# A change to a kernel

A Trainium2 kernel in raw Bass. Each change is traced through the code before it is run; then its result is given, and at the end why.

## The inputs

From the reference program:

~~~python
D_MODEL = 1024
BATCH = 1
SEQ = 256
DEPTH = 2
CHUNK = 64
Q_BLOCK = 128
RMS_EPS = 1e-6
D_FF = 2816
POOL_WINDOWS = (2, 4, 8, 16)
POOL_GROUP = D_MODEL // 8
POOL_WIDTH = POOL_GROUP * len(POOL_WINDOWS)
FOX_HEADS = 8
FOX_HEAD_DIM = D_MODEL // (2 * FOX_HEADS)
FOX_WIDTH = FOX_HEADS * FOX_HEAD_DIM
AB_IN = POOL_WIDTH + 3 * FOX_WIDTH + FOX_HEADS
AB_MIX = POOL_WIDTH + FOX_WIDTH
MLA_HEADS = 16
MLA_NOPE = 64
MLA_ROPE = 32
MLA_V = 64
MLA_Q_LORA = 256
MLA_KV_LORA = 128
MLA_IN = MLA_Q_LORA + MLA_KV_LORA + MLA_ROPE
ROPE_THETA = 10000.0
N_EVEN = (DEPTH + 1) // 2
N_ODD = DEPTH // 2
N_A_LAYERS = DEPTH // 2
N_B_LAYERS = DEPTH - N_A_LAYERS
EPS = 1e-6
NEG = -1e30
M_HEADS = 8
M_DV = D_MODEL // M_HEADS
M_DQK = M_DV // 2
M_CHUNK = 64
N_QH = 16
N_KVH = 4
HEAD_DIM = 64
CMP_BLOCK = 32
CMP_STRIDE = 16
CMP_HIDDEN = 256
SEL_BLOCK = 64
SEL_TOPK = 16
WINDOW = 512
Q_BLOCK_2 = 64
FORCE_SCORE = 1e4
_drawn_inputs = setup_inputs
def setup_inputs(seed=0):
    out = dict(first_inputs(seed))
    for name, value in second_inputs(seed + 1).items():
        if name != "x":
            out[name + "_2"] = value
    return out
def setup_inputs(seed=0):
    import zlib
    import numpy as np
    out = dict(_drawn_inputs(seed))
    spreads = {}
    factors = {'mla_q_norm': 6.131,
     'mla_kv_norm': 4.02,
     'ffn_norm_2': 3.245,
     'a_g_head_2': 5.45,
     'kv_norm_2': 8.0,
     'cmp_pe_2': 8.0,
     'k_norm_2': 8.0,
     'b_q_norm_2': 8.0}
    for name, (base, spread) in spreads.items():
        noise = np.random.default_rng([zlib.crc32(name.encode()), seed]).standard_normal(out[name].shape)
        drawn = base * np.exp(spread * noise) if base else spread * noise
        out[name] = __import__('jax').numpy.asarray(drawn.astype(out[name].dtype))
    for name, factor in factors.items():
        out[name] = (out[name] * factor).astype(out[name].dtype)
    return out
~~~

## The kernel

This version passes the check below. Parts that the changes do not touch are left out, as marked.

~~~python
from contextlib import ExitStack
import numpy as np
import concourse.bass as bass
from concourse import mybir
F32 = mybir.dt.float32
F32R = mybir.dt.float32r
I32 = mybir.dt.int32
ALU = mybir.AluOpType
ACT = mybir.ActivationFunctionType
AX = mybir.AxisListType
P = 128
S = 256
NT = S // P
D = 1024
KC = D // P
F = 2816
EPS = 1e-6
NEG = -1e30
FOX_H, FOX_D = 8, 64
MLA_H, NOPE, ROPE, MLA_V = 16, 64, 32, 64
QK = NOPE + ROPE
Q_LORA, KV_LORA = 256, 128
MLA_IN = Q_LORA + KV_LORA + ROPE
ML_H, ML_DK, ML_DV = 8, 64, 128
NQ, NKV, HD = 16, 4, 64
CMP_BLOCK, CMP_STRIDE, CMP_HID = 32, 16, 256
NCMP = (S - CMP_BLOCK) // CMP_STRIDE + 1
# ... lines 28 to 30 left out
ARENA = 8224
# ... lines 32 to 47 left out
        at, n = CONST[name]
# ... lines 49 to 53 left out
    for at, g in MASKS.values():
        mask = np.where(r[None, :] // g <= r[:, None] // g, 0.0, NEG)
# ... lines 56 to 69 left out
GAIN_ROWS = {}
# ... lines 71 to 80 left out
    return dict(src=src, cut=cut, half=half)
# ... lines 82 to 95 left out
    mla = [[rows(mi, 0, 4, 0, MLA_IN), rows(mi, 4, 4, 0, MLA_IN), wide(qb, 0, 1024)],
           [last_q, wide(kvb, 0, 2048), o(mo, 0)], [o(mo, 1), o(mo, 2), o(mo, 3)]]
# ... lines 98 to 104 left out
    c1 = lambda kind, half: rows(w1[kind], 8 * half, 8, 0, CMP_HID)
# ... lines 106 to 114 left out
UNITS = {"fox": 3 * FOX_H // 4, "mla": 3 * MLA_H // 4, "nsa": NKV * NSA_GROUP}
BASE = {"fox": 0, "mla": UNITS["fox"], "nsa": UNITS["fox"] + UNITS["mla"]}
class Stream:
    def __init__(self, units):
        self.first, self.blocks, self.odd = {}, [], set()
# ... lines 120 to 126 left out
        self.count, self.slot_last, self.landing, self.raw_last, self.done = {}, {}, {}, {}, {}
# ... lines 128 to 185 left out
SMALL = {"fox_f": (0, FOX_H), "ml_if": (64, 2 * ML_H), "nsa_g": (192, 3 * NQ)}
NSMALL = 192 + 8 * 48
def blocks_program(nc, W, out):
# ... lines 189 to 193 left out
    with ctx:
        def sb(name, shape, dt=F32):
            return ctx.enter_context(nc.sbuf_tensor(name, shape, dt))
        def sem(name):
            return ctx.enter_context(nc.semaphore(name))
# ... lines 199 to 203 left out
        xh = sb("xh", [P, KC, S], F32R)
        xl = sb("xl", [P, KC, S], F32R)
        mh = sb("mh", [P, KC, S], F32R)
        ml = sb("ml", [P, KC, S], F32R)
# ... lines 208 to 214 left out
        arena = sb("arena", [P, ARENA])
# ... lines 216 to 219 left out
        A = [ctx.enter_context(nc.psum_tensor(f"A{i}", [P, 512], F32)) for i in range(4)]
        G = [ctx.enter_context(nc.psum_tensor(f"G{i}", [P, 512], F32)) for i in range(2)]
        X = [ctx.enter_context(nc.psum_tensor(f"X{i}", [P, 512], F32)) for i in range(2)]
        TB = [G[0], G[1], X[0], X[1]]
        NB = [A[0], A[2], A[1], A[3]]
        GB = [[G[0], G[1]], [X[0], X[1]]]
        def cut(buf, at, *shape):
            n = int(np.prod(shape))
            flat = buf[:, at:at + n]
            if len(shape) == 1:
                return flat
            names = "abcd"[:len(shape)]
            return flat.rearrange(f"p ({' '.join(names)}) -> p {' '.join(names)}", **dict(zip(names, shape)))
# ... lines 233 to 235 left out
        ident, tri = cst("ident"), cst("tri")
        ident_r = const_r[:, 0:P]
        pick_r = const_r[:, P:P + 8]
        masks_r = {name: const_r[:, P + 8 + 5 * P * i:P + 8 + 5 * P * (i + 1)] for i, name in enumerate(MASKS)}
        def gcol(name, i):
            at = GAIN_ROWS[name][0] + i
            return gain[:, at:at + 1]
        _st = [0]
        def stat(*shape):
            at = _st[0]
            _st[0] += int(np.prod(shape))
            assert _st[0] <= 208, _st[0]
            return cut(st, at, *shape)
        yf = y[:].rearrange("p t n -> p (t n)")
        mhf, mlf = mh[:].rearrange("p c n -> p (c n)"), ml[:].rearrange("p c n -> p (c n)")
        sumsq, meansq, rstd, rstd2 = stat(2), stat(2), stat(2), stat(2)
# ... lines 252 to 258 left out
        x_landed = [sem(f"x_landed{t}") for t in range(NT)]
        masks_landed = sem("masks_landed")
        const_landed, rows_landed, small_landed, w2_landed = (sem("const_landed"), sem("rows_landed"),
                                                              sem("small_landed"), sem("w2_landed"))
        gfin_landed = sem("gfin_landed")
        gain0_landed, gain0_turned = sem("gain0_landed"), sem("gain0_turned")
        rows_turned, gain_ready = sem("rows_turned"), sem("gain_ready")
        small_hi, small_ready = sem("small_hi"), sem("small_ready")
        raw_landed = [[sem(f"raw{p}{u}_landed") for u in KINDS] for p in (0, 1)]
        hi_done = [sem(f"hi{u}_done") for u in KINDS]
        lo_done = [sem(f"lo{u}_done") for u in KINDS]
        used = [sem(f"used{u}") for u in KINDS]
        h_ready, sq_done, ms_ready, rstd_ready = sem("h_ready"), sem("sq_done"), sem("ms_ready"), sem("rstd_ready")
        turned = sem("turned")
        xhi_done, xlo_done, acc_done = sem("xhi_done"), sem("xlo_done"), sem("acc_done")
        sig_ready, gated_done, hid_done = sem("sig_ready"), sem("gated_done"), sem("hid_done")
        hid_turned, hidh_done, hidl_done = sem("hid_turned"), sem("hidh_done"), sem("hidl_done")
        stored = sem("stored")
        tlin_out, small_done, row_out = sem("tlin_out"), sem("small_done"), sem("row_out")
        small_sum, small_out = sem("small_sum"), sem("small_out")
# ... lines 279 to 286 stand in the diff
        ev = {}
        def event(name):
            if name not in ev:
                ev[name] = sem(name)
            return ev[name]
        T0 = stream.first
# ... lines 293 to 299 left out
        fox = dict(u=cut(arena, 0, 4, UP), s1=cut(arena, 1088, 4, UP), s2=cut(arena, 2176, 4, UP),
                   q=(xl[:, 0:4, :], xl[:, 4:KC, :]), q_in=cut(arena, 3264, 4, S), k_in=cut(arena, 4288, 4, S),
                   k=([x[:].rearrange("p a (b s) -> p (a b) s", b=2) for x in (hidh, hidl)],
                      [mh[:, 4:KC, :], ml[:, 4:KC, :]]),
                   v=cut(arena, 5312, NT, FOX_H, HD + 1),
                   pw=cut(arena, 6352, 4, P), diff=cut(arena, 6864, 4, S), o=cut(yf, 1024, NT, FOX_H * HD),
                   z=cut(yf, 0, 16), e=cut(yf, 16, 16), logf=cut(yf, 32, 16), nz=cut(yf, 64, 16),
                   fix=cut(yf, 512, 64), bf=stat(FOX_H))
# ... lines 308 to 314 stand in the diff
                   t1=cut(work, 0, 16, 16), t2=cut(work, 256, 16, 16), pos=stat(2), posi=stat(2))
        mls = dict(q=cut(arena, 0, 4, S), k=cut(arena, 1024, 4, S), v=cut(arena, 2048, NT, ML_H, ML_DV + 1),
                   og=cut(arena, 4112, KC, S), o=cut(arena, 6160, NT, ML_H, ML_DV + 1),
                   z=cut(yf, 0, NT, 16), F=cut(yf, 32, NT, 8), e=cut(yf, 48, NT, 8), logf=cut(yf, 64, NT, 8),
                   nz=cut(yf, 80, NT, 8), R=cut(yf, 96, NT, 8), den=cut(yf, 112, NT, 8),
                   ssq=cut(yf, 128, NT, 8), a=cut(yf, 144, NT, 8), b=cut(yf, 160, NT, 8), c=cut(yf, 176, NT, 8),
                   d=cut(yf, 192, NT, 8), m=cut(yf, 208, NT, 8), top=cut(yf, 512, 2, P + S), li=cut(yf, 1280, S),
                   bif=stat(2 * ML_H), junk=cut(work, 1792, P), sc=cut(yf, 512, 4, S))
        nsa = dict(kS=cut(arena, 0, NKV, S), kW=cut(arena, 1024, NKV, S), kC=cut(arena, 2048, NKV, CP),
# ... lines 324 to 330 left out
                   ss=cut(st, pair_at, 32), ms=cut(st, pair_at + 32, 32), rs=stat(32))
# ... lines 332 to 341 left out
        def half_views(tile, u):
# ... lines 343 to 354 left out
            if u == 2 and block in stream.odd:
                hi, lo = mhf[:, t * n:(t + 1) * n], mlf[:, t * n:(t + 1) * n]
            else:
                hi, lo = wh[:, t, u, 0:n], wl[:, t, u, 0:n]
            return (r, *(x.rearrange("p (c n) -> p c n", c=shape[0]) for x in (hi, lo)))
        def prepare_hi(tile, u, turn=None):
            if tile >= stream.tiles or not stream.real(tile, u):
                return
            r, hi, _ = half_views(tile, u)
# ... lines 364 to 368 left out
            nc.scalar.activation(hi, r, ACT.Copy).then_inc(hi_done[u], 1)
        def prepare_lo(tile, u, turn=None):
            if tile >= stream.tiles or not stream.real(tile, u):
                return
            r, hi, lo = half_views(tile, u)
            at = 0 if turn is None else turn
            nc.vector.wait_ge(hi_done[u], n_of[tile, u] + 4 * at)
            nc.vector.tensor_tensor(lo, r, hi.bitcast(F32), ALU.subtract).then_inc(lo_done[u], 1)
# ... lines 377 to 381 left out
        KV_C, KV_K = (A[2], A[3], G[0], G[1]), (G[0], G[1], A[1], A[3])
# ... lines 383 to 390 left out
                    (2, 0, "q", 2), (2, 1, "k", 0), (2, 2, "k", 2), (3, 0, "q", 3), (3, 1, "k", 1), (3, 2, "k", 3)],
            "mlstm": [(0, 0, "q", 0), (0, 1, "q", 2), (0, 2, "k", 0), (1, 0, "q", 1), (1, 1, "q", 3), (1, 2, "k", 1),
                      (2, 0, "k", 2), (3, 0, "k", 3), (4, 2, "og", 0), (5, 2, "og", 1), (6, 0, "og", 2),
                      (6, 1, "og", 4), (6, 2, "og", 6), (7, 0, "og", 3), (7, 1, "og", 5), (7, 2, "og", 7)],
# ... lines 395 to 405 stand in the diff
            "mlstm": [(2, 1, 0, 1, 0), (2, 2, 2, 1, 0), (3, 1, 1, 1, 0), (3, 2, 3, 1, 0), (4, 0, 4, 1, 0),
                      (4, 1, 6, 1, 0), (5, 0, 5, 1, 0), (5, 1, 7, 1, 0)],
            "kv": [(0, 0, 0, 2, 0), (1, 0, 2, 2, 0), (0, 1, 4, 2, 0), (1, 1, 6, 2, 0), (0, 2, 0, 2, 1), (1, 2, 2, 2, 1),
                   (2, 0, 4, 2, 1), (3, 0, 6, 2, 1), (2, 1, 0, 2, 2), (3, 1, 2, 2, 2), (2, 2, 4, 2, 2),
# ... lines 410 to 413 left out
        def unit_of(name, n):
            if name == "nsa":
                kvg, j = n // NSA_GROUP, n % NSA_GROUP
                heads = (4 * kvg + j,) if j < 4 else (4 * kvg + 2 * (j - 4), 4 * kvg + 2 * (j - 4) + 1)
                return 1 if j < 4 else 0, heads
            at, j = n // 3 * 4, n % 3
            return (1, (at + 2 * j, at + 2 * j + 1)) if j < 2 else (0, tuple(range(at, at + 4)))
# ... lines 421 to 426 left out
        def wait_half(eng, name, tile, u):
            by, n = done_at[T0[name] + tile, u]
            eng.wait_ge(used[by], n)
# ... lines 430 to 435 stand in the diff
                wait_half(eng, "mla", *MLA_B[q // 2][:2])
            else:
                eng.wait_ge(event("mla_b_done"), q + 1 - sum(ends[:q]))
        block = ctx.enter_context(nc.Block())
        @block.sync
        def _(sp):
# ... lines 442 to 444 left out
            def load(block_no, u, src, turn=None):
# ... lines 446 to 448 left out
                sp.dma_start(raw_view(block_no, u), src).then_inc(raw_landed[block_no % 2][u], 16)
            def ffn_block(gate, up, down, base, b, turn=None):
                c0 = 256 * b if turn is None else 512 * turn + 256 * b
# ... lines 452 to 454 left out
            def late_loads():
                sp.dma_start(masks_in, W["const"][:, NCONST:]).then_inc(masks_landed, 16)
                at = 0
                for name in list(GAIN_ROWS)[1:]:
                    first, n = GAIN_ROWS[name]
                    if name in ("k_norm_2", "b_q_norm_2"):
                        for d in (0, HD):
                            sp.dma_start(rows_in[first:first + n, d:d + HD], W[name]).then_inc(rows_landed, 16)
                            at += 16
                    else:
                        src = W[name]
                        if len(src.shape) == 1:
                            src = src.rearrange("(r p) -> r p", p=P)
                        elif src.shape[1] != P:
                            src = src.rearrange("a (r p) -> (a r) p", p=P)
                        sp.dma_start(rows_in[first:first + n, 0:P], src).then_inc(rows_landed, 16)
# ... lines 471 to 502 left out
        def _(pool):
            def row(dram, n):
                return dram.rearrange("(a n) -> a n", a=1).to_broadcast([P, n])
            def small_loads():
                for name, src in (("fox_f", W["ab_w_in"][:, 2048:2056]), ("ml_if", W["a_w_in_2"][:, 2048:2064]),
                                  ("nsa_g", W["b_w_in_2"][:, NQ * HD:NQ * HD + 3 * NQ])):
                    c0, n = SMALL[name]
                    pool.dma_start(small_in[:, c0:c0 + KC * n].rearrange("p (c n) -> p c n", n=n),
                                   src.rearrange("(c p) n -> p c n", p=P)).then_inc(small_landed, 16)
# ... lines 512 to 521 left out
            def link(ins):
                chain[0] += 1
                ins.then_inc(pool_chain, 1)
                pool.wait_ge(pool_chain, chain[0])
# ... lines 526 to 544 left out
            for n, name in enumerate(NORMS):
# ... lines 546 to 556 left out
                if name == "mlstm":
                    for f in range(2):
                        part = slice(4 * f, 4 * f + 4)
# ... lines 560 to 566 left out
                if name == "nsa":
# ... lines 568 to 570 left out
                    for kvg in range(NKV):
                        if kvg >= 2:
                            pool.wait_ge(event("nsa_qd_turned"), 2 * kvg - 2)
                        for t in range(NT):
                            pool.wait_ge(event("nsa_q"), t + 1)
                            src = nsa["q"][:, t, S * kvg:S * (kvg + 1)].rearrange("p (h n) -> p h n", n=HD)
# ... lines 577 to 580 left out
        def _(pe):
# ... lines 582 to 720 left out
            def rows(name, entry, banks, seen, total, firsts=False):
                tile, u, c0, nch, g = entry
# ... lines 723 to 741 left out
            def small_sums(key, bank):
                c0, n = SMALL[key]
# ... lines 744 to 758 left out
            def w_out(name, between=None):
                def part(i, q):
# ... lines 761 to 765 left out
                def wait_part(i):
                    tile, u, c = WOUT[name][i]
                    pe.wait_ge(lo_done[u], n_of[T0[name] + tile, u])
                    pe.wait_ge(o_lo, o_count(name, c))
# ... lines 770 to 794 left out
            def whole_mask(name, t):
                at = 2 * P if t else 3 * P
                block = masks_r[name][:, at:at + (t + 1) * P]
                return block.unsqueeze(1).to_broadcast([P, 4 // (t + 1), (t + 1) * P])
            def turn(name, n):
                pe.wait_ge(unit_e, BASE[name] + n + 1)
# ... lines 801 to 803 left out
            def values(name, n, v_of):
                t, heads = unit_of(name, n)
                pe.wait_ge(unit_et, BASE[name] + n + 1)
                if n >= 2:
                    pe.wait_ge(unit_n, BASE[name] + n - 1)
                for l in range(4 // (t + 1)):
                    v = v_of(heads, l)
                    for kb in range(t + 1):
                        i = l * (t + 1) + kb
# ... lines 813 to 818 stand in the diff
                    pe.wait_ge(unit_e, BASE[name] + n - 1)
                w = (t + 1) * P
                mm(G[n % 2][:, :].rearrange("p (l s) -> p l s", s=w), ident_r, whole_mask(mask, t), start=True, stop=False)
                for l, h_ in enumerate(heads):
                    o = G[n % 2][:, l * w:(l + 1) * w]
                    if rows_of:
                        mm(o, pick_r[:, h_:h_ + 1].to_broadcast([P, P]), rows_of[:, 0:w], start=False, stop=False)
                    qh, ql, kh, kl = pairs(h_)
                    at = slice(t * P, (t + 1) * P)
                    last = mm3(o, qh[:, at], ql[:, at], kh[:, 0:w], kl[:, 0:w], False, l == len(heads) - 1)
                last.then_inc(unit_s, 1)
            def turn_out(name, o, first, chunks):
                if name == "nsa":
                    pe.wait_ge(event("nsa_oc_out"), NKV)
                else:
                    pe.wait_ge(unit_n, BASE[name] + UNITS[name])
                for b in range(chunks // 2):
# ... lines 836 to 840 left out
                    last.then_inc(o_turned, 1)
# ... lines 842 to 846 left out
            def fox_mixer():
# ... lines 848 to 870 left out
                pe.wait_ge(o_lo, 4)
                pe.wait_ge(row_out, 1)
                def pairs(h_):
                    c, odd = h_ // 2, h_ % 2
                    return fox["q"][0][:, c, :], fox["q"][1][:, c, :], fox["k"][0][odd][:, c, :], fox["k"][1][odd][:, c, :]
# ... lines 876 to 884 left out
            def running_sums(logf, by_token, by_head, done):
                if by_token is not None:
                    mm(by_token[:, 0:8], tri[:, 0:P], logf[:, 0, 0:8], start=True, stop=True)
                    mm(by_token[:, 8:16], tri[:, P:S], logf[:, 0, 0:8], start=True, stop=False)
                    mm(by_token[:, 8:16], tri[:, 0:P], logf[:, 1, 0:8], start=False, stop=True)
                for at in (0, 32):
                    mm(by_head[at:at + 8, 0:S], logf[:, 0, 0:8], tri, start=True, stop=False)
                    last = mm(by_head[at:at + 8, P:S], logf[:, 1, 0:8], tri[:, 0:P], start=False, stop=True)
                last.then_inc(done, 1)
            def mla_mixer():
# ... lines 895 to 909 stand in the diff
                    for i in range(NT):
                        q = 2 * g + i
                        if q >= 4:
                            pe.wait_ge(event("mla_b_out"), q - 3)
                        for j in range(nch):
                            tok, col = slice(i * P, (i + 1) * P), slice(512 * w0, 512 * (w0 + 1))
                            last = mm3(A[q % 4][:, :], cTh[:, c0 + j, tok], cTl[:, c0 + j, tok], sh[:, j, col],
# ... lines 917 to 920 left out
                            last.then_inc(event("mla_b_done"), 1)
                pe.wait_ge(event("mla_b_out"), 14)
                pe.wait_ge(event("mla_roped"), 1)
# ... lines 924 to 944 stand in the diff
                    if n >= 1:
                        values("mla", n - 1, lambda heads, l: mla["v"][:, :, heads[l], :])
                turn_out("mla", mla["o"], 0, KC)
# ... lines 948 to 1176 left out
        def _(act):
            A_ = nc.scalar.activation
            chain = [0]
            def link(ins):
                chain[0] += 1
                ins.then_inc(act_chain, 1)
                act.wait_ge(act_chain, chain[0])
# ... lines 1184 to 1187 left out
            def prep(name, tile, kinds=KINDS):
                for u in kinds:
                    prepare_hi(T0[name] + tile, u)
# ... lines 1191 to 1268 left out
            def exponents(name, n):
# ... lines 1270 to 1277 left out
                last.then_inc(unit_e, 1)
            def turned_out(name, n):
                act.wait_ge(unit_t, BASE[name] + n + 1)
                if n >= 2:
                    act.wait_ge(unit_pv, BASE[name] + n - 1)
                A_(probs_t[:, n % 2, :], X[n % 2][:, :], ACT.Copy).then_inc(unit_et, 1)
            def split_out(name, chunks):
                for n, c in enumerate(x for x in CHUNKS if x < chunks):
                    act.wait_ge(o_turned, TURNED_BEFORE[name] + c // 2 + 1)
                    if c % 2:
                        act.wait_ge(o_lo, o_count(name, c - 1 + KC - chunks))
                    A_(mh[:, c + KC - chunks, :], TB[c // 2][:, c % 2 * S:(c % 2 + 1) * S], ACT.Copy).then_inc(o_hi, 1)
            act.wait_ge(gain0_turned, 1)
            A_(gain[:, 0:FIRST_GAINS], X[0][:, 0:FIRST_GAINS], ACT.Copy).then_inc(gain_ready, 1)
            act.wait_ge(gain_ready, 1)
            def small_weights():
# ... lines 1294 to 1297 left out
                for i, name in enumerate(MASKS):
                    src, dst = masks_in[:, 3 * P * i:3 * P * (i + 1)], masks_r[name]
# ... lines 1300 to 1307 left out
                A_(pe_col[:], X[0][:, P:P + 32], ACT.Copy).then_inc(gain_ready, 1)
                act.wait_ge(small_landed, SMALL_COUNT)
                for i, (c0, n) in enumerate(SMALL.values()):
                    A_(small_h[:, c0:c0 + KC * n], small_in[:, c0:c0 + KC * n], ACT.Copy).then_inc(small_hi, 1)
            def fox_mixer():
                start("fox")
                factor_out(1)
                def split_keys(b):
                    act.wait_ge(tlin_out, (9, 12)[b])
                    for odd in range(2):
                        last = A_(fox["k"][0][odd][:, b::2, :], fox["k_in"][:, b::2, :], ACT.Copy,
                                  scale=cst("halves")[:, odd:odd + 1])
# ... lines 1320 to 1337 left out
                for t in range(NT):
                    last = A_(fox["v"][:, t, :, 0:HD], A[t][:, :].rearrange("p (h n) -> p h n", n=HD), ACT.Copy,
                              scale=rstd[:, t:t + 1])
                last.then_inc(row_out, 1)
                for g in range(4):
                    act.wait_ge(event("fox_pooled"), g + 1)
                    A_(mh[:, g, :], TB[g][:, 0:S], ACT.Copy, scale=gcol("pool_scale", g)).then_inc(o_hi, 1)
# ... lines 1345 to 1350 left out
                prep("fox", 6, (2,))
                prep("fox", 7, (2,))
                prep("fox", 8, (0, 1))
                prep("fox", 9, (0, 1))
# ... lines 1355 to 1363 stand in the diff
                        A_(mla["cn"][:, t, c0:c1], mla["cin"][:, t, c0:c1], ACT.Square,
                           accum_out=mla["ss"][:, t, i:i + 1]).then_inc(event("mla_sq"), 1)
# ... lines 1366 to 1381 stand in the diff
                            q = 2 * g + t
                            h0 = 4 * (g - 3)
                            wait_latent(act, q)
# ... lines 1385 to 1412 stand in the diff
                prep("mla", 4, (2,))
                prep("mla", 5, (1, 2))
                prep("mla", 6, (0, 1))
                prep("mla", 7, (0, 1))
            def mlstm_mixer():
# ... lines 1418 to 1429 left out
                for tile in range(2, 8):
                    prep("mlstm", tile + 2)
                    if tile == 5:
                        wait_rows(act, "mlstm")
                        for t in range(NT):
                            for n in range(2):
                                last = A_(mls["v"][:, t, 4 * n:4 * n + 4, 0:ML_DV],
                                          A[2 * t + n][:, :].rearrange("p (h n) -> p h n", n=ML_DV), ACT.Copy,
                                          scale=rstd[:, t:t + 1])
# ... lines 1439 to 1442 left out
                A_(mls["b"], mls["m"], ACT.Exp, scale=-1.0).then_inc(event("ml_em"), 1)
# ... lines 1444 to 1463 left out
                for c in range(ML_H):
                    act.wait_ge(event("ml_mix"), c + 1)
                    A_(mh[:, c, :], mls["sc"][:, c % 4, :], ACT.Copy).then_inc(o_hi, 1)
# ... lines 1467 to 1470 left out
            def kv_stage():
# ... lines 1472 to 1482 left out
                def selected_out(br):
                    wait_rows(act, "kv", 1 + br)
                    v = (nsa["vS"], nsa["vW"])[br]
                    for t in range(NT):
                        bank, r = ((X, A)[br])[t], rstd[:, t:t + 1]
                        A_(nsa["ksw"][:, t, 4 * br:4 * br + 4, :], bank[:, 0:S].rearrange("p (g n) -> p g n", n=HD),
                           ACT.Copy, scale=r).then_inc(event("kv_ksw"), 1)
# ... lines 1490 to 1495 left out
                for b in range(4):
                    act.wait_ge(event("kv_c_turned"), b + 1)
                    src = KV_C[b][:, :].rearrange("p (g s) -> p g s", g=2)
# ... lines 1499 to 1510 left out
            def with_compress():
# ... lines 1512 to 1529 left out
                for b, bank in enumerate(KV_K):
# ... lines 1531 to 1534 left out
                    A_(dst, bank[:, :].rearrange("p (g s) -> p g s", g=2), ACT.Copy,
                       scale=k_gain[:, 1 + b // 2:2 + b // 2]).then_inc(event("kv_k_out"), 1)
# ... lines 1537 to 1554 left out
                A_(nsa["kC"][:, :, 0:NCMP], X[0][:, 448:508].rearrange("p (g c) -> p g c", g=NKV), ACT.Copy,
                   scale=k_gain[:, 0:1]).then_inc(event("kv_done"), 1)
# ... lines 1557 to 1614 left out
        def _(dve):
            V = nc.vector
            chain = [0]
            def link(ins):
                chain[0] += 1
                ins.then_inc(dve_chain, 1)
                dve.wait_ge(dve_chain, chain[0])
            def prep(name, tile, kinds=KINDS):
                for u in kinds:
                    prepare_lo(T0[name] + tile, u)
# ... lines 1625 to 1729 left out
            def low(dst, src, hi, done):
                return V.tensor_tensor(dst, src, hi.bitcast(F32), ALU.subtract).then_inc(done, 1)
            def maxima(name, n):
                dve.wait_ge(unit_s, BASE[name] + n + 1)
                count = 4 // (unit_of(name, n)[0] + 1)
                V.tensor_reduce(lane_max[:, n % 4, 0:count], G[n % 2][:, :].rearrange("p (l s) -> p l s", l=count), AX.X,
                                ALU.max, negate=True).then_inc(unit_m, 1)
            def divide(name, n, o):
                t, heads = unit_of(name, n)
# ... lines 1739 to 1744 left out
                part = o[:, t, HD * heads[0]:HD * (heads[-1] + 1)].rearrange("p (l n) -> p l n", n=HD)
# ... lines 1746 to 1770 left out
            def fox_mixer():
# ... lines 1772 to 1774 left out
                def split_keys(b):
                    dve.wait_ge(event("fox_qk_hi"), b + 1)
                    for odd in range(2):
                        hi, lo = (fox["k"][i][odd][:, b::2, :] for i in range(2))
# ... lines 1779 to 1806 left out
                for g in range(4):
                    dve.wait_ge(o_hi, g + 1)
                    V.scalar_tensor_tensor(ml[:, g, :], TB[g][:, 0:S], gcol("pool_scale", g),
                                           mh[:, g, :].bitcast(F32), ALU.mult, ALU.subtract
                                           ).then_inc(o_lo, 1)
# ... lines 1812 to 1822 left out
            def mla_mixer():
# ... lines 1824 to 1833 left out
                for off, dst in ((0.0, mla["rs_in"]), (0.25, mla["rc_in"])):
                    link(V.tensor_scalar(mla["turn"], mla["ang"], 1.0 / two_pi, off, ALU.mult, ALU.add))
                    link(V.tensor_scalar(mla["turn"], mla["turn"], big, big, ALU.add, ALU.subtract))
                    src = mla["ang"]
                    for c in parts:
                        link(V.scalar_tensor_tensor(dst, mla["turn"], -c, src, ALU.mult, ALU.add))
                        src = dst
                    if off:
                        link(V.tensor_scalar(dst, dst, np.pi / 2, None, ALU.add))
# ... lines 1843 to 1864 stand in the diff
                    link(V.tensor_tensor(t2, x2, sin, ALU.mult))
                    V.tensor_tensor(o1, x1, cos, ALU.mult)
                    link(V.tensor_tensor(o2, x2, cos, ALU.mult))
                    V.tensor_tensor(o1, o1, t2, ALU.subtract)
                    last = V.tensor_tensor(o2, o2, t1, ALU.add)
                    last.then_inc(done, 1) if done is not None else link(last)
                at = Q_LORA + KV_LORA
                cin, kr = mla["cin"], mla["kr"]
                rotate(cin[:, :, at:at + R2], cin[:, :, at + R2:at + ROPE], kr[:, :, 0:R2], kr[:, :, R2:ROPE],
                       mla["cos"], mla["sin"], mla["t1"][:, 0:NT, :], mla["t2"][:, 0:NT, :])
# ... lines 1875 to 1903 stand in the diff
                prep("mla", 4, (2,))
                prep("mla", 5, (1, 2))
                prep("mla", 6, (0, 1))
                prep("mla", 7, (0, 1))
                residual("mla", 1.0)
            def mlstm_mixer():
# ... lines 1910 to 1948 left out
                for n in range(8):
                    src, dst, back = top[:, n % 2, P:], top[:, 1 - n % 2, P:], top[:, n % 2, P - 2 ** n:P + S - 2 ** n]
# ... lines 1951 to 1969 left out
                def measure(f):
                    part = slice(4 * f, 4 * f + 4)
# ... lines 1972 to 1978 left out
                    V.tensor_scalar(a_[:, :, part], a_[:, :, part], 1.0 / ML_DV, EPS, ALU.mult, ALU.add).then_inc(event("ml_ms"), 1)
                def scale(f):
                    part = slice(4 * f, 4 * f + 4)
# ... lines 1982 to 2019 left out
            def kv_stage():
# ... lines 2021 to 2033 left out
                ss = nsa["ss"][:, 0:16].rearrange("p (t g) -> p t g", t=NT)
                def blocks(kind):
                    dve.wait_ge(event("kv_c_cols"), 4 if kind else 2)
                    for jh in range(2):
                        src = nsa["cT"][:, 4 * kind:4 * kind + 4, 16 * jh:16 * jh + CMP_STRIDE * NCMP]
                        src = src.rearrange("p g (c j e) -> p j g c e", c=NCMP, e=2)[:, :, :, :, 0]
# ... lines 2040 to 2066 left out
                V.tensor_scalar(nsa["ms"][:, 0:16], nsa["ss"][:, 0:16], 1.0 / HD, EPS, ALU.mult, ALU.add
                                ).then_inc(mx_ready, 1)
# ... lines 2069 to 2079 left out
                    V.tensor_tensor(dup[:, :, d, :], k, wide(nsa["rs"][:, 0:16].unsqueeze(2), 16, HD), ALU.mult
                                    ).then_inc(event("kv_dup"), 1)
# ... lines 2082 to 2090 left out
                V.tensor_scalar(nsa["ms"][0:60, 16:17], nsa["ss"][0:60, 16:17], 1.0 / HD, EPS, ALU.mult, ALU.add
                                ).then_inc(mx_ready, 1)
# ... lines 2093 to 2114 left out
                    link(V.tensor_reduce(rt(nsa["ss"], t), y[:, t, :].rearrange("p (r n) -> p r n", n=HD), AX.X, ALU.add))
                    V.tensor_scalar(rt(nsa["ms"], t), rt(nsa["ss"], t), 1.0 / HD, EPS, ALU.mult, ALU.add).then_inc(mx_ready, 1)
# ... lines 2117 to 2119 left out
                    V.tensor_tensor(q, q, wide(nsa["rs"][:, 16 * t:16 * t + 16].unsqueeze(2), NQ, HD), ALU.mult
                                    ).then_inc(event("nsa_q"), 1)
# ... lines 2122 to 2243 left out
~~~

## The check

Each version is built for the chip and then run in the instruction-level simulator with its race detector on. The run must end, and the outputs must be finite and agree with the reference within bounds. A version can fail by a data race, a semaphore race, a deadlock, NaN or inf, wrong values, a read of memory that it has not written, or a refusal by the build. The simulator fills memory that was never written with NaN and refuses most reads of bytes that still belong to an earlier tile. The race detector takes semaphore waits and drains, with what follows from them, as order. Queue order serves between TensorE's matmuls and transposes, except in the row-tile case below; on another engine it does not order a compute instruction's write after an earlier compute instruction's read, whatever the distance. It also counts as data races, when nothing orders them, two engines on one PSUM bank and 32-partition quadrant, reads included; two matmuls from different row tiles of one tiling mode into one bank and quadrant; and two Pool instructions in which different Q7 cores both read or both write the same 16 partitions, the cores being counted from each operand's start partition. A wait on an engine's compute instruction covers its earlier compute instructions. Most reads of SBUF or PSUM bytes last written under another tensor's name are refused, padding included.

## Change 1, to the kernel above

~~~diff
--- before.py
+++ after.py
@@ -279,8 +279,8 @@
         dve_chain, act_chain, pool_chain = sem("dve_chain"), sem("act_chain"), sem("pool_chain")
         st_ready, e_done, w_done, pv_done, o_out = (sem("st_ready"), sem("e_done"), sem("w_done"), sem("pv_done"),
                                                     sem("o_out"))
-        o_turned, o_hi, o_lo, qk_turned, qk_hi, qk_lo = (sem("o_turned"), sem("o_hi"), sem("o_lo"), sem("qk_turned"),
-                                                         sem("qk_hi"), sem("qk_lo"))
+        o_turned, o_hi, o_lo, qk_turned, qk_out_a, qk_out_v = (sem("o_turned"), sem("o_hi"), sem("o_lo"), sem("qk_turned"),
+                                                               sem("qk_out_a"), sem("qk_out_v"))
         mx_ready, mx_pow = sem("mx_ready"), sem("mx_pow")
         unit_s, unit_m, unit_e, unit_t = sem("unit_s"), sem("unit_m"), sem("unit_e"), sem("unit_t")
         unit_et, unit_pv, unit_n = sem("unit_et"), sem("unit_pv"), sem("unit_n")
@@ -308,7 +308,7 @@
         mla = dict(q=cut(arena, 0, NT, MLA_H * QK), k=cut(arena, 3072, NT, MLA_H * QK),
                    v=cut(arena, 6144, NT, MLA_H, MLA_V + 1),
                    cin=cut(yf, 0, NT, MLA_IN), cn=cut(yf, 832, NT, Q_LORA + KV_LORA),
-                   qk=((xh, xl), (mh, ml)), o=y[:],
+                   o=cut(arena, 0, NT, MLA_H * QK)[:, :, 0:MLA_H * MLA_V], eps=stat(NT), rq=stat(NT),
                    cos=cut(st, pair_at, NT, 16), sin=cut(st, pair_at + 32, NT, 16), ss=stat(NT, 2), ms=stat(NT, 2), rs=stat(NT, 2),
                    rs_in=cut(yf, 1600, NT, 16), rc_in=cut(yf, 1632, NT, 16), ang=cut(yf, 1664, NT, 16),
                    turn=cut(yf, 1696, NT, 16), kr=cut(yf, 1760, NT, ROPE),
@@ -395,11 +395,12 @@
         }
         MLA_B = [(0, 2, 0, 0, 2), (1, 2, 0, 0, 2), (2, 0, 0, 0, 2),
                  (2, 1, 0, 2, 1), (2, 1, 1, 2, 1), (3, 1, 0, 2, 1), (3, 1, 1, 2, 1)]
+        MLA_C = (X[0], X[1], A[0])
         def MLA_TURNS(n):
             if n < 0:
-                return (6 + 2 * n + 2, 2)
-            at = 4 * (n // 3 + 2) + (n % 3)
-            return (at, (1, 1, 2)[n % 3]) if at < MLA_H else (0, 0)
+                return (4, 2) if n == -2 else (0, 0)
+            at = 6 + 4 * (n // 3) + (0, 2, 3)[n % 3]
+            return (at, (2, 1, 1)[n % 3]) if at < MLA_H else (0, 0)
         ROWS = {
             "fox": [(4, 0, 0, 2, 0), (4, 1, 4, 2, 0), (5, 0, 2, 2, 0), (5, 1, 6, 2, 0)],
             "mla": [(0, 0, 0, 2, 0), (1, 0, 2, 2, 0), (0, 1, 4, 2, 0), (1, 1, 6, 2, 0)],
@@ -430,6 +431,13 @@
         def wait_rows(eng, name, g=0):
             tile, u = [e[:2] for e in ROWS[name] if e[4] == g][-1]
             wait_half(eng, name, tile, u)
+        def wait_head(eng, i):
+            eng.wait_ge((qk_out_v, qk_out_a)[i % 2], i // 2 + 1)
+        def head_at(i):
+            s = i % 6
+            if s < 4:
+                return yf[0:QK, 2 * S * s:2 * S * (s + 1)].rearrange("p (a s) -> p a s", a=2)
+            return mla["k"][0:QK, :, S * (s - 4):S * (s - 3)]
         def wait_latent(eng, q):
             ends = [(g < 3 or w0 == 1) and i == 1 for g, (_, _, w0, _, _) in enumerate(MLA_B) for i in range(NT)]
             if ends[q]:
@@ -813,6 +821,17 @@
                         last = mm(A[n % 2][:, (HD + 1) * l:(HD + 1) * (l + 1)], probs_t[:, n % 2, i * P:(i + 1) * P],
                                   v[:, kb, :], start=kb == 0, stop=kb == t)
                 last.then_inc(unit_pv, 1)
+            def scores_full(name, n, mask, pairs):
+                t, heads = unit_of(name, n)
+                if n >= 2:
+                    pe.wait_ge(unit_e, BASE[name] + n - 1)
+                w = (t + 1) * P
+                mm(G[n % 2][:, :].rearrange("p (l s) -> p l s", s=w), ident_r, whole_mask(mask, t), start=True, stop=False)
+                for l, h_ in enumerate(heads):
+                    q, k = pairs(h_)
+                    last = mm(G[n % 2][:, l * w:(l + 1) * w], q[:, t * P:(t + 1) * P], k[:, 0:w], start=False,
+                              stop=l == len(heads) - 1)
+                last.then_inc(unit_s, 1)
             def scores3(name, n, mask, pairs, rows_of=None):
                 t, heads = unit_of(name, n)
                 if n >= 2:
@@ -895,15 +914,15 @@
                 seen = [0]
                 for e in ROWS["mla"]:
                     rows("mla", e, [[[G[0]], [G[1]]]], seen, KC, True)
-                pe.wait_ge(event("mla_cn"), 2)
+                pe.wait_ge(event("mla_cin"), 2)
                 for c in range(3):
                     for t in range(NT):
-                        last = nc.tensor.transpose(TB[c][:, t * P:(t + 1) * P],
-                                                   mla["cn"][:, t, c * P:(c + 1) * P], ident)
+                        last = nc.tensor.transpose(MLA_C[c][:, t * P:(t + 1) * P],
+                                                   mla["cin"][:, t, c * P:(c + 1) * P], ident)
                     last.then_inc(event("mla_c_turned"), 1)
                 cTh, cTl = (b[:, 0:3 * S].rearrange("p (c s) -> p c s", c=3) for b in (mhf, mlf))
-                pe.wait_ge(event("mla_c_lo"), 3)
                 for g, (tile, u, w0, c0, nch) in enumerate(MLA_B):
+                    pe.wait_ge(event("mla_c_lo"), 2 if g < 3 else 3)
                     t = T0["mla"] + tile
                     _, sh, sl = half_views(t, u)
                     pe.wait_ge(lo_done[u], n_of[t, u])
@@ -924,21 +943,22 @@
                 def turn_heads(first, count):
                     for i in range(first, first + count):
                         if i >= 2:
-                            pe.wait_ge(qk_lo, i - 1)
+                            wait_head(pe, i - 2)
                         for b, src in enumerate((mla["q"], mla["q"], mla["k"], mla["k"])):
                             last = nc.tensor.transpose(A[2 + i % 2][0:QK, b * P:(b + 1) * P],
                                                        src[:, b % 2, QK * i:QK * (i + 1)], ident)
                         last.then_inc(qk_turned, 1)
                 def pairs(h_):
-                    hi, lo = mla["qk"][h_ // 4 % 2]
-                    q, k = 2 * (h_ % 4), 2 * (h_ % 4) + 1
-                    return hi[0:QK, q, :], lo[0:QK, q, :], hi[0:QK, k, :], lo[0:QK, k, :]
+                    part = head_at(h_)
+                    return part[:, 0, :], part[:, 1, :]
                 turn_heads(0, 4)
                 for n in range(-2, UNITS["mla"] + 1):
                     if n + 2 < UNITS["mla"]:
-                        if n % 3 == 1:
-                            pe.wait_ge(qk_lo, 4 * ((n + 2) // 3) + 4)
-                        scores3("mla", n + 2, "chunk64", pairs)
+                        if (n + 2) % 3 < 2:
+                            at = 4 * ((n + 2) // 3) + 2 * ((n + 2) % 3)
+                            wait_head(pe, at)
+                            wait_head(pe, at + 1)
+                        scores_full("mla", n + 2, "chunk64", pairs)
                     turn_heads(*MLA_TURNS(n))
                     if 0 <= n < UNITS["mla"]:
                         turn("mla", n)
@@ -1355,9 +1375,17 @@
             def mla_mixer():
                 start("mla")
                 prep("mla", 2, (0, 1))
+                at = Q_LORA + KV_LORA
                 wait_rows(act, "mla")
                 for t in range(NT):
-                    A_(mla["cin"][:, t, :], G[t][:, 0:MLA_IN], ACT.Copy, scale=rstd[:, t:t + 1]).then_inc(event("mla_cin"), 1)
+                    A_(mla["cin"][:, t, 0:at], G[t][:, 0:at], ACT.Copy).then_inc(event("mla_cin"), 1)
+                for t in range(NT):
+                    last = A_(mla["cin"][:, t, at:MLA_IN], G[t][:, at:MLA_IN], ACT.Copy, scale=rstd[:, t:t + 1])
+                last.then_inc(event("mla_rope_in"), 1)
+                for c in range(3):
+                    act.wait_ge(event("mla_c_turned"), c + 1)
+                    g = gcol("mla_q_norm", c) if c < 2 else gcol("mla_kv_norm", 0)
+                    A_(mhf[:, c * S:(c + 1) * S], MLA_C[c][:, 0:S], ACT.Copy, scale=g).then_inc(event("mla_c_hi"), 1)
                 act.wait_ge(event("mla_cin"), 2)
                 for t in range(NT):
                     for i, (c0, c1) in enumerate(((0, Q_LORA), (Q_LORA, Q_LORA + KV_LORA))):
@@ -1366,16 +1394,14 @@
                 act.wait_ge(event("mla_ang"), 2)
                 A_(mla["sin"], mla["rs_in"], ACT.Sin).then_inc(event("mla_cs"), 1)
                 A_(mla["cos"], mla["rc_in"], ACT.Sin).then_inc(event("mla_cs"), 1)
-                for c in range(3):
-                    act.wait_ge(event("mla_c_turned"), c + 1)
-                    g = gcol("mla_q_norm", c) if c < 2 else gcol("mla_kv_norm", 0)
-                    A_(mhf[:, c * S:(c + 1) * S], TB[c][:, 0:S], ACT.Copy, scale=g).then_inc(event("mla_c_hi"), 1)
+                prep("mla", 5, (0,))
+                act.wait_ge(event("mla_rq"), 1)
                 for g in range(7):
                     if g < 3:
                         for t in range(NT):
                             q = 2 * g + t
                             wait_latent(act, q)
-                            A_(mla["q"][:, t, 512 * g:512 * (g + 1)], A[q % 4][:, :], ACT.Copy, scale=QK ** -0.5
+                            A_(mla["q"][:, t, 512 * g:512 * (g + 1)], A[q % 4][:, :], ACT.Copy, scale=mla["rq"][:, t:t + 1]
                                ).then_inc(event("mla_b_out"), 1)
                     else:
                         for t in range(NT):
@@ -1385,28 +1411,26 @@
                             src = A[q % 4][:, :].rearrange("p (h n) -> p h n", h=4)
                             k = mla["k"][:, t, :].rearrange("p (h n) -> p h n", n=QK)[:, h0:h0 + 4, 0:NOPE]
                             v = mla["v"][:, t, h0:h0 + 4, 0:MLA_V]
-                            A_(k, src[:, :, 0:NOPE], ACT.Copy)
-                            A_(v, src[:, :, NOPE:], ACT.Copy).then_inc(event("mla_b_out"), 1)
+                            r = mla["rs"][:, t, 1:2]
+                            A_(k, src[:, :, 0:NOPE], ACT.Copy, scale=r)
+                            A_(v, src[:, :, NOPE:], ACT.Copy, scale=r).then_inc(event("mla_b_out"), 1)
                     if g == 0:
-                        prep("mla", 2, (2,))
-                        prep("mla", 3)
-                    if g == 3:
-                        prep("mla", 4, (0,))
-                    if g == 5:
-                        prep("mla", 4, (1,))
-                        prep("mla", 5, (0,))
-                act.wait_ge(event("mla_roped"), 1)
-                def heads_hi(first, count):
+                        prep("mla", 3, (1,))
+                prep("mla", 2, (2,))
+                prep("mla", 3, (2,))
+                prep("mla", 4, (0, 1))
+                A_(mla["eps"][:, 0:1], mla["eps"][:, 1:2], ACT.Exp)
+                def heads_out(first, count):
                     for i in range(first, first + count):
-                        act.wait_ge(qk_turned, i + 1)
-                        at = 2 * (i % 4)
-                        A_(mla["qk"][i // 4 % 2][0][0:QK, at:at + 2, :],
-                           A[2 + i % 2][0:QK, :].rearrange("p (a s) -> p a s", a=2), ACT.Copy).then_inc(qk_hi, 1)
-                heads_hi(0, 4)
+                        if i % 2:
+                            act.wait_ge(qk_turned, i + 1)
+                            A_(head_at(i),
+                               A[2 + i % 2][0:QK, :].rearrange("p (a s) -> p a s", a=2), ACT.Copy).then_inc(qk_out_a, 1)
+                heads_out(0, 4)
                 for n in range(-2, UNITS["mla"]):
                     if 0 <= n + 1 < UNITS["mla"]:
                         exponents("mla", n + 1)
-                    heads_hi(*MLA_TURNS(n))
+                    heads_out(*MLA_TURNS(n))
                     if n >= 0:
                         turned_out("mla", n)
                 split_out("mla", KC)
@@ -1843,22 +1867,22 @@
                     V.tensor_scalar(dst, dst, -3.1415925, 3.1415925, ALU.max, ALU.min).then_inc(event("mla_ang"), 1)
                     dve.wait_ge(event("mla_ang"), 1 if off == 0.0 else 2)
                 dve.wait_ge(event("mla_sq"), 4)
+                link(V.tensor_scalar(mla["eps"], meansq, EPS, None, ALU.mult))
                 for i, n in enumerate((Q_LORA, KV_LORA)):
-                    last = V.tensor_scalar(mla["ms"][:, :, i], mla["ss"][:, :, i], 1.0 / n, EPS, ALU.mult, ALU.add)
+                    last = V.scalar_tensor_tensor(mla["ms"][:, :, i], mla["ss"][:, :, i], 1.0 / n, mla["eps"], ALU.mult, ALU.add)
                 last.then_inc(mx_ready, 1)
-                dve.wait_ge(mx_pow, 1)
-                for t in range(NT):
-                    for i, (c0, c1) in enumerate(((0, Q_LORA), (Q_LORA, Q_LORA + KV_LORA))):
-                        last = V.tensor_scalar(mla["cn"][:, t, c0:c1], mla["cin"][:, t, c0:c1], mla["rs"][:, t, i:i + 1],
-                                               None, ALU.mult)
-                    last.then_inc(event("mla_cn"), 1)
                 for c in range(3):
                     g = gcol("mla_q_norm", c) if c < 2 else gcol("mla_kv_norm", 0)
                     dve.wait_ge(event("mla_c_hi"), c + 1)
-                    V.scalar_tensor_tensor(mlf[:, c * S:(c + 1) * S], TB[c][:, 0:S], g,
+                    V.scalar_tensor_tensor(mlf[:, c * S:(c + 1) * S], MLA_C[c][:, 0:S], g,
                                            mhf[:, c * S:(c + 1) * S].bitcast(F32), ALU.mult, ALU.subtract
                                            ).then_inc(event("mla_c_lo"), 1)
+                dve.wait_ge(mx_pow, 1)
+                V.tensor_scalar(mla["rq"], mla["rs"][:, :, 0], QK ** -0.5, None, ALU.mult).then_inc(event("mla_rq"), 1)
+                prep("mla", 5, (0,))
+                prep("mla", 3, (1,))
                 dve.wait_ge(event("mla_cs"), 2)
+                dve.wait_ge(event("mla_rope_in"), 1)
                 R2 = ROPE // 2
                 def rotate(x1, x2, o1, o2, cos, sin, t1, t2, done=None):
                     V.tensor_tensor(t1, x1, sin, ALU.mult)
@@ -1875,29 +1899,27 @@
                 for t in range(NT):
                     k = mla["k"][:, t, :].rearrange("p (h n) -> p h n", n=QK)[:, :, NOPE:QK]
                     last = V.tensor_copy(k, wide(kr[:, t, :].unsqueeze(1), MLA_H, ROPE))
-                prep("mla", 2, (2,))
-                prep("mla", 3)
-                prep("mla", 4, (0,))
-                dve.wait_ge(event("mla_b_out"), 6)
                 for t in range(NT):
+                    dve.wait_ge(event("mla_b_out"), 5 + t)
                     q = mla["q"][:, t, :].rearrange("p (h n) -> p h n", n=QK)
                     x1, x2 = q[:, :, NOPE:NOPE + R2], q[:, :, NOPE + R2:QK]
                     rotate(x1, x2, x1, x2, wide(mla["cos"][:, t, :].unsqueeze(1), MLA_H, R2),
                            wide(mla["sin"][:, t, :].unsqueeze(1), MLA_H, R2), mla["t1"], mla["t2"],
                            event("mla_roped") if t == NT - 1 else None)
-                prep("mla", 4, (1,))
-                prep("mla", 5, (0,))
-                def heads_lo(first, count):
+                prep("mla", 2, (2,))
+                prep("mla", 3, (2,))
+                prep("mla", 4, (0, 1))
+                def heads_out(first, count):
                     for i in range(first, first + count):
-                        dve.wait_ge(qk_hi, i + 1)
-                        at = 2 * (i % 4)
-                        hi, lo = (x[0:QK, at:at + 2, :] for x in mla["qk"][i // 4 % 2])
-                        low(lo, A[2 + i % 2][0:QK, :].rearrange("p (a s) -> p a s", a=2), hi, qk_lo)
-                heads_lo(0, 4)
+                        if i % 2 == 0:
+                            dve.wait_ge(qk_turned, i + 1)
+                            V.tensor_copy(head_at(i),
+                                          A[2 + i % 2][0:QK, :].rearrange("p (a s) -> p a s", a=2)).then_inc(qk_out_v, 1)
+                heads_out(0, 4)
                 for n in range(-2, UNITS["mla"] + 1):
                     if n + 2 < UNITS["mla"]:
                         maxima("mla", n + 2)
-                    heads_lo(*MLA_TURNS(n))
+                    heads_out(*MLA_TURNS(n))
                     if n >= 1:
                         divide("mla", n - 1, mla["o"])
                 split_out("mla", KC)
~~~

### Trace

1. Hunks in order.
- Semaphores: `qk_hi`/`qk_lo` become `qk_out_a`/`qk_out_v`.
- `mla["o"]` moves into the arena under q; `eps` and `rq` are new stats.
- `MLA_C = (X[0], X[1], A[0])` is new, and `MLA_TURNS` is renumbered.
- New helpers are `wait_head` and `head_at` (six slots in yf and `mla["k"]`).
- `scores_full` does plain fp32 matmuls.
- PE: latent transposes read `cin` and write `MLA_C`; the wait on `mla_c_lo` is 2 for g < 3, else 3; `turn_heads` and `pairs` change.
- ACT: unscaled `cin`, a separate rope copy, `c_hi` moved earlier, the row scale moved to the latent evacuation, and odd heads copied out.
- DVE: eps scaled by `meansq`, `c_lo` from `MLA_C`, `rq`, preps moved, and even heads copied out.

2. Arithmetic of the norm. `cin` is now unscaled by the row factor r. With mean square m of x, r² is about 1/(m+EPS). The old statistic was r²·mean(c²)+EPS; the new one is mean(c²)+EPS·`meansq`. If `meansq` already holds m+EPS, then rsqrt of the new one equals r times the old result. Its writer is left out, but any difference is of order EPS. Q takes `rq` = rs·QK^-0.5, and k and v take `rs[:, t, 1:2]`. The rope columns keep `rstd`. The algebra holds.

3. Turn schedule. After `turn_heads(0, 4)`, n=-2 gives (4,2), n=-1 nothing, n=0 (6,2), n=1 (8,1), n=2 (9,1), n=3 (10,2), n=4 (12,1), n=5 (13,1), n=6 (14,2), and n=7 computes 16 and gives (0,0). All 16 heads appear once. Scores for unit 3 at n=1 need heads 4 and 5, turned at n=-2. Unit 4 at n=2 needs 6 and 7, turned at n=0. Unit 6 at n=4 needs 8 and 9, turned at n=1 and n=2. The wait for head i is on `i // 2 + 1` of its parity's semaphore, which head i's copy reaches. No cycle appears here.

4. Are slots reused too early? Head 6 takes slot 0. Head 0 is last read by unit 2 (heads 0..3), whose scores PE issues at n=0 before turning head 6. The DVE copy waits for `qk_turned` 7, and a wait on a PE instruction covers its earlier ones. Head 10 takes slot 4, last read by unit 5, issued at n=3 just before. The rule closes both.

5. Slots 4 and 5 lie in `mla["k"]` columns 0:256 and 256:512. Head 4's copy overwrites keys of heads 0..2, already transposed. Head 5's copy waits for `qk_turned` 6, and key head 5 ends at column 576, so only keys up to head 5 are touched. Heads 6 and up begin at column 576. This is safe.

6. `o` over q: unit n writes columns 64h to 64h+64. Unit 0 is divided at n=1 into 0:128, by when heads 0..7 have been turned (q columns 0:768). Unit 2 at n=3 reaches 256 and unit 11 reaches 1024 at n=12, after head 15 was turned at n=6. `unit_pv` follows those transposes on PE, and `divide` must depend on the values. The exact waits in `divide` are partly left out, but no column conflict shows.

7. Latent banks. PE runs, for c = 0, 1, 2, `transpose(MLA_C[c][:, t * P:(t + 1) * P], ...)`, so c=2 fills A[0] columns 0:256. ACT waits for `mla_c_turned` c+1 and reads `MLA_C[c][:, 0:S]`, incrementing `mla_c_hi`. DVE waits for `mla_c_hi` c+1 and reads the same bank, incrementing `mla_c_lo`. Within each c, ACT and DVE are ordered. In the old code the three banks were TB[0..2] = G[0], G[1], X[0], none of which the latent matmuls use. A[0] is new here.

8. Who next writes A[0]? First trip of the MLA_B loop: g=0, entry (0, 2, 0, 0, 2). PE waits `mla_c_lo` >= 2, then `lo_done[2]` for tile 0. For i=0, q=0, so `if q >= 4` adds no wait, and the first `mm3` writes `A[q % 4]` = A[0], all 512 columns. Question: can anything make PE wait for the third reads of A[0]? The value 2 proves DVE's read for c=1 and, through it, ACT's `mla_c_hi` 2. ACT's read for c=2 (third `c_hi`) and DVE's read for c=2 (third `c_lo`) come after those points.

9. Does `lo_done[2]` help? It would only if tile 0's low half were made by DVE after the third `c_lo`. The DVE code from the c loop on is printed: `prep("mla", 5, (0,))`, `prep("mla", 3, (1,))`, then (2,2), (3,2), (4,0/1). Tile 0 is not among them, so its increment precedes the c loop. On ACT, the preps printed after `c_hi` do not include tile 0 either. The lines between the wait and the matmul are all printed, and no other wait stands there. The `mla_b_out` waits begin at q=4.

10. Consequence. The relaxed count follows the data: g < 3 (query weights) uses c=0 and 1 only, and the kv latent is needed from g=3. It does not follow the bank. PE's write to A[0] is unordered with ACT's read and with DVE's read of the same bytes. The Trainium skill's PSUM page also calls such an overlap on one bank and quadrant a collision, with wrong data for the reader. PE may overwrite the kv latent before it is split, so wrong values could follow. The detector judges by order, so a lucky timing does not hide it.

11. Middle and last trips: q=1..3 use A[1..3], not latent banks. q=4 rewrites A[0] after `mla_b_out` 1; ACT is in order and past `c_hi`. At g=3 the wait for 3 comes too late for the g=0 write.

12. Remaining places, briefly. The DVE head copies read A[2] (even i) and ACT reads A[3] (odd i), each turned again only after `wait_head(pe, i - 2)`, so that is ordered. `scores_full` writes G[n % 2] as before, in fp32 within one bank group. The operands of `scalar_tensor_tensor` for `ms` are SBUF only and legal. `eps` is linked before use by DVE, and ACT's dummy `Exp` on it runs after `mla_rq`, which follows DVE's reads.

13. Weighing. The one fault found is the A[0] write at g=0, q=0, against the c=2 reads. It is unordered on every schedule and is met early in the MLA mixer, before head turning or any output comparison. Wrong values would be secondary. The forecast is a data race on PSUM bank A[0].

Verdict before the run: it fails with a data race (chance of passing: 4 in 100).

### Result

The version failed with a data race.

~~~text
PsumBankConflict: PSUM bank conflict (core 0): PE WRITE(A0) and the earlier DVE READ(A0) both use PSUM bank 0, partitions 0-31, and nothing orders them: the earlier instruction is DVE instruction #577 and engine PE is only synchronized with DVE instructions through #576.
Prior Instruction I-13272 : DVE TensorScalarPtr wait:S[mla_c_hi]>=3 out=[dt.float32r@ml_set+512:[[2048, 128], [1, 256]]] in=[dt.float32@A0_set:[[512, 128], [1, 256]], dt.float32@gain_set+106:[[123, 128], [1, 1]], dt.float32@mh_set+512:[[2048, 128], [1, 256]]] op0=AluOpType.mult reverse0=False op1=AluOpType.subtract reverse1=False apply_transpose=False is_tensor_scalar_addr=False is_scalar_tensor_tensor=True is_tensor_tensor_scan=False negate_second_output=False  update:S[mla_c_lo]++1
Current Instruction I-3615 :  PE Matmult wait:S[lo2_done]>=75 out=[dt.float32@A0_set:[[512, 128], [1, 512]]] in=[dt.float32r@wh_set+2048:[[6144, 128], [1, 512]], dt.float32r@mh_set:[[2048, 128], [1, 128]]] start_tensor_calc=True stop_tensor_calc=False tile_size=(128, 128) tile_position=(0, 0) 
~~~

## Trying a fix

Steps 8 to 10 found this fault. The message names DVE instruction #577, the `mla_c_lo` operation waiting for `mla_c_hi` 3 and reading `A0`; PE is synchronized only through #576. Its matmul waits on `lo2_done` 75, which orders nothing here. PE must wait for `mla_c_lo` 3 before g=0.

~~~diff
--- before.py
+++ after.py
@@ -923,5 +923,5 @@
                 cTh, cTl = (b[:, 0:3 * S].rearrange("p (c s) -> p c s", c=3) for b in (mhf, mlf))
                 for g, (tile, u, w0, c0, nch) in enumerate(MLA_B):
-                    pe.wait_ge(event("mla_c_lo"), 2 if g < 3 else 3)
+                    pe.wait_ge(event("mla_c_lo"), 3)
                     t = T0["mla"] + tile
                     _, sh, sl = half_views(t, u)
~~~

Count 3 covers DVE's read of `A[0]`, which itself waited for the third `mla_c_hi`, so ACT's read is covered too. Neither side needs a latent matmul before reaching that count, so the wait adds no cycle. Early transposes, plain fp32 scores and deferred scaling stay. The main remaining risk is the new order of `prep("mla", 5, (0,))` before tile 4, whose counts rest on left-out lines; the first run stopped before testing it. Chance of passing: 83 in 100.

The patched version deadlocked.

~~~text
DeadlockException: Deadlock detected!
simulate(): machine quiescent with 17 timeline(s) still parked — deadlock:
  core 0 I-10302: parked on SemWait { wait: SyncWait { sync_type: semaphore, id: 190, ant_name: Some("mla_b_done"), wait_mode: sem_ge_imm, wait_value: Some(7), wait_reg: None }, receive_overhead_ns: 8 }
  core 0 I-10303: parked on DeviceAcquire { device: Engine { engine: Activation, component: WAIT_STAGE }, role: OTHER, parts: DeviceParts { mask: 65535, mode: 0 } }
  core 0 I-10305: parked on DeviceAcquire { device: Engine { engine: Activation, component: WAIT_STAGE }, role: OTHER, parts: DeviceParts { mask: 65535, mode: 0 } }
  core 0 I-10306: parked on DeviceAcquire { device: Engine { engine: Activation, component: WAIT_STAGE }, role: OTHER, parts: DeviceParts { mask: 65535, mode: 0 } }
[cut]
~~~

### A second try, on top of the first

The race on `A[0]` is gone, and a fault it hid shows. The message is cut. By `wait_latent`, ACT's parked wait for `mla_b_done` 7 is q=10, the first trip of g=5, for which PE needs `lo_done[1]` of tile 3. On DVE, `prep("mla", 5, (0,))` stands before `prep("mla", 3, (1,))`. Kind 0 counts likely follow tile order, so the low half of tile 5 waits for a `hi_done[0]` count that includes tile 4. ACT makes tile 4 only after its latent loop: a cycle. The change set it off by moving tile 5 first. One repair is to put it after tile 4 on both engines. The change also dropped kind 0 of tile 3, which the old `prep("mla", 3)` covered; restoring it is harmless, since `prepare_hi` and `prepare_lo` skip unreal halves.

~~~diff
--- before.py
+++ after.py
@@ -1395,5 +1395,4 @@
                 A_(mla["sin"], mla["rs_in"], ACT.Sin).then_inc(event("mla_cs"), 1)
                 A_(mla["cos"], mla["rc_in"], ACT.Sin).then_inc(event("mla_cs"), 1)
-                prep("mla", 5, (0,))
                 act.wait_ge(event("mla_rq"), 1)
                 for g in range(7):
@@ -1418,6 +1417,7 @@
                         prep("mla", 3, (1,))
                 prep("mla", 2, (2,))
-                prep("mla", 3, (2,))
+                prep("mla", 3, (0, 2))
                 prep("mla", 4, (0, 1))
+                prep("mla", 5, (0,))
                 A_(mla["eps"][:, 0:1], mla["eps"][:, 1:2], ACT.Exp)
                 def heads_out(first, count):
@@ -1880,5 +1880,4 @@
                 dve.wait_ge(mx_pow, 1)
                 V.tensor_scalar(mla["rq"], mla["rs"][:, :, 0], QK ** -0.5, None, ALU.mult).then_inc(event("mla_rq"), 1)
-                prep("mla", 5, (0,))
                 prep("mla", 3, (1,))
                 dve.wait_ge(event("mla_cs"), 2)
@@ -1908,6 +1907,7 @@
                            event("mla_roped") if t == NT - 1 else None)
                 prep("mla", 2, (2,))
-                prep("mla", 3, (2,))
+                prep("mla", 3, (0, 2))
                 prep("mla", 4, (0, 1))
+                prep("mla", 5, (0,))
                 def heads_out(first, count):
                     for i in range(first, first + count):
~~~

DVE now reaches tile 3 of kind 1 without a count from ACT's later work, so PE can finish all latent trips. Kind 0 is then prepared as tiles 4, 5 on both engines, in the old order, after the latent matmuls that use the slots. Reuse waits and the load order rest on left-out lines. Later head copies, the moved `mla["o"]` and the numerical bounds have not yet been reached by a run, so some risk stays. Chance of passing: 77 in 100.

The patched version passed the check.

The run confirms that the two tries together pass, not on a chip. Count 3 cures the race but gives up the earlier query start. "PE must wait for `mla_c_lo` 3 before g=0" holds while the third latent sits in `A[0]`; `A[3]` with count 2 at g=0 and count 3 from g=1 is another place to mend, since the loop first writes `A[3]` at q=3, in g=1. The tile 5 move gives up its early preparation; its count order was guessed from left-out lines.

## Why change 1 failed

Before the change the latents used `TB[c]`, outside the `A` banks, and PE waited for all three low parts. The change removed both protections. The deciding rule, from the check and the Trainium skill's PSUM page, is that two engines on one bank and quadrant need an order. That page says the chip does not arbitrate: colliding reads mostly return wrong data, so the results on a chip could be wrong too (not run).

The second fault falls under a different rule: an engine must not wait for a count that its partner can reach only after work that waits for that engine. In the kernel before the change, both engines prepared kind 0 of tile 4 before tile 5. The deadlock, and the pass once that order was restored, fit a count taken in tile order. `n_of` is left out.

The trace in hindsight. For the race, steps 8 and 9 decided it: count 2, the first write to `A[0]`, and no help from `lo_done[2]`. The turn schedule of step 3, recounted, gives heads 4-5, 6-7, 8, 9, 10-11, 12, 13, 14-15, and q=4 waits for `mla_b_out` 1, as stated.

Step 2 rested on the left-out writer of `meansq`, and step 6 on left-out waits in `divide`. The patched version keeps both parts of the change and passes, which settles those doubts for this check.

Step 13 counted one fault. The trace never tested `prep("mla", 5, (0,))` standing ahead of `prep("mla", 4, (0, 1))` against `n_of`. With the race closed, the first try deadlocked. The order of events between the engines is printed, but the count itself rests on left-out lines.

To carry over. When a scratch result moves into a PSUM bank that a later rotating loop also writes, and a wait is relaxed by which data the consumer needs, check the relaxed count against the bank's last reader before the loop's first write to it. When preparations that share one counting semaphore are moved, check also that their order still matches the counts that are waited for.
